# New column layout, with a wider row pitch and per-stage starts, for the split hidden activations and the convolution outputs in the shared SBUF region

A Trainium2 kernel in raw Bass, reviewed for correctness before it was run.

## The reference

~~~python
import math
import jax, jax.numpy as jnp
from jax import lax
import numpy as np
D_MODEL = 1024
BATCH = 1
SEQ = 256
DEPTH = 2
N_MIXERS = 2
N_META = 16
D_FF = 2816
CONV_WIDTH = 3
HEAD_DIM = 64
V_DIM = 2 * HEAD_DIM
N_HEADS = D_MODEL // (2 * HEAD_DIM)
ROT_DIM = HEAD_DIM // 4
ROPE_THETA = 500000.0
Q_BLOCK = 128
FRONT_PAD = Q_BLOCK - N_META
N_CONV_LAYERS = (DEPTH + N_MIXERS - 1) // N_MIXERS
N_ATTN_LAYERS = DEPTH // N_MIXERS
NORM_EPS = 1e-6
SUBLN_EPS = 1e-5
NEG_INF = -1e30
def rms_norm(t, g, eps=NORM_EPS):
    t32 = t.astype(jnp.float32)
    t32 = t32 * lax.rsqrt(jnp.mean(t32 * t32, axis=-1, keepdims=True) + eps)
    return t32.astype(t.dtype) * g.astype(t.dtype)
def swiglu(h, w_gu, w_down):
    g, u = jnp.split(h @ w_gu, 2, axis=-1)
    return (jax.nn.silu(g) * u) @ w_down
def short_conv_mixer(h, w_in, conv_w, w_out):
    b, c, xt = jnp.split(h @ w_in, 3, axis=-1)
    u = c * xt
    u = lax.conv_general_dilated(
        u, conv_w[:, None, :].astype(u.dtype),
        window_strides=(1,), padding=((CONV_WIDTH - 1, 0),),
        dimension_numbers=('NWC', 'WIO', 'NWC'),
        feature_group_count=u.shape[-1])
    return (b * u) @ w_out
def partial_rope(t, cos, sin):
    half = ROT_DIM // 2
    t1 = t[..., :half]
    t2 = t[..., half:ROT_DIM]
    c = cos[None, :, None, None, :]
    s = sin[None, :, None, None, :]
    return jnp.concatenate([t1 * c - t2 * s, t1 * s + t2 * c, t[..., ROT_DIM:]], axis=-1)
def diff_attention_mixer(h, w_qkv, lam_p, subln_g, w_o, lambda_init):
    bsz, seq_len, d = h.shape
    dt = h.dtype
    q, k, v = jnp.split(h @ w_qkv, 3, axis=-1)
    q = q.reshape(bsz, seq_len, N_HEADS, 2, HEAD_DIM)
    k = k.reshape(bsz, seq_len, N_HEADS, 2, HEAD_DIM)
    v = v.reshape(bsz, seq_len, N_HEADS, V_DIM)
    pos = jnp.arange(seq_len, dtype=jnp.float32)
    inv_freq = ROPE_THETA ** (-jnp.arange(0, ROT_DIM, 2, dtype=jnp.float32) / ROT_DIM)
    ang = pos[:, None] * inv_freq[None, :]
    cos = jnp.cos(ang).astype(dt)
    sin = jnp.sin(ang).astype(dt)
    q = partial_rope(q, cos, sin)
    k = partial_rope(k, cos, sin)
    q = jnp.pad(q, ((0, 0), (FRONT_PAD, 0), (0, 0), (0, 0), (0, 0))).transpose(0, 2, 3, 1, 4)
    k = jnp.pad(k, ((0, 0), (FRONT_PAD, 0), (0, 0), (0, 0), (0, 0))).transpose(0, 2, 3, 1, 4)
    v = jnp.pad(v, ((0, 0), (FRONT_PAD, 0), (0, 0), (0, 0))).transpose(0, 2, 1, 3)
    lp = seq_len + FRONT_PAD
    lam32 = lam_p.astype(jnp.float32)
    lam = (jnp.exp(jnp.sum(lam32[0] * lam32[1])) - jnp.exp(jnp.sum(lam32[2] * lam32[3]))
           + lambda_init)
    scale = HEAD_DIM ** -0.5
    outs = []
    for j in range(lp // Q_BLOCK):
        q0, q1 = j * Q_BLOCK, (j + 1) * Q_BLOCK
        qb = q[:, :, :, q0:q1]
        kb = k[:, :, :, :q1]
        vb = v[:, :, :q1]
        s = jnp.einsum('bhcqd,bhckd->bhcqk', qb, kb).astype(jnp.float32) * scale
        qi = jnp.arange(q0, q1)[:, None]
        ki = jnp.arange(q1)[None, :]
        mask = (ki <= qi) & (ki >= FRONT_PAD)
        p = jax.nn.softmax(jnp.where(mask, s, NEG_INF), axis=-1)
        a = p[:, :, 0] - lam * p[:, :, 1]
        outs.append(jnp.einsum('bhqk,bhkv->bhqv', a.astype(dt), vb))
    o = jnp.concatenate(outs, axis=2)[:, :, FRONT_PAD:]
    o = rms_norm(o, subln_g, SUBLN_EPS) * (1.0 - lambda_init)
    o = o.transpose(0, 2, 1, 3).reshape(bsz, seq_len, d)
    return o @ w_o
def first_inputs(seed: int = 0) -> dict:
    key = jax.random.key(seed)
    ks = jax.random.split(key, 20)
    def nrm(k, shape, scale):
        return jax.random.normal(k, shape, jnp.float32) * scale
    def gains(k, shape):
        return 1.0 + nrm(k, shape, 0.02)
    D = D_MODEL
    return {
        'x': nrm(ks[0], (BATCH, SEQ, D), 1.0),
        'meta_tokens': nrm(ks[1], (N_META, D), 1.0),
        'ln_ffn1': gains(ks[2], (DEPTH, 2, D)),
        'ffn1_w_gu': nrm(ks[3], (DEPTH, D, 2 * D_FF), D ** -0.5),
        'ffn1_w_down': nrm(ks[4], (DEPTH, D_FF, D), D_FF ** -0.5),
        'ln_mix': gains(ks[5], (DEPTH, 2, D)),
        'conv_w_in': nrm(ks[6], (N_CONV_LAYERS, D, 3 * D), D ** -0.5),
        'conv_w': nrm(ks[7], (N_CONV_LAYERS, CONV_WIDTH, D), CONV_WIDTH ** -0.5),
        'conv_w_out': nrm(ks[8], (N_CONV_LAYERS, D, D), D ** -0.5),
        'attn_w_qkv': nrm(ks[9], (N_ATTN_LAYERS, D, 3 * D), D ** -0.5),
        'attn_lambda': nrm(ks[10], (N_ATTN_LAYERS, 4, HEAD_DIM), 0.1),
        'attn_subln_g': gains(ks[11], (N_ATTN_LAYERS, V_DIM)),
        'attn_w_o': nrm(ks[12], (N_ATTN_LAYERS, D, D), D ** -0.5),
        'ln_ffn2': gains(ks[13], (DEPTH, 2, D)),
        'ffn2_w_gu': nrm(ks[14], (DEPTH, D, 2 * D_FF), D ** -0.5),
        'ffn2_w_down': nrm(ks[15], (DEPTH, D_FF, D), D_FF ** -0.5),
    }
def first_block(x, meta_tokens, ln_ffn1, ffn1_w_gu, ffn1_w_down, ln_mix,
              conv_w_in, conv_w, conv_w_out, attn_w_qkv, attn_lambda,
              attn_subln_g, attn_w_o, ln_ffn2, ffn2_w_gu, ffn2_w_down):
    bsz = x.shape[0]
    meta = jnp.broadcast_to(meta_tokens.astype(x.dtype)[None], (bsz, N_META, x.shape[-1]))
    h = jnp.concatenate([meta, x], axis=1)
    for i in range(DEPTH):
        f = swiglu(rms_norm(h, ln_ffn1[i, 0]), ffn1_w_gu[i], ffn1_w_down[i])
        h = h + 0.5 * rms_norm(f, ln_ffn1[i, 1])
        hn = rms_norm(h, ln_mix[i, 0])
        j = i // N_MIXERS
        if i % N_MIXERS == 0:
            m = short_conv_mixer(hn, conv_w_in[j], conv_w[j], conv_w_out[j])
        else:
            lambda_init = 0.8 - 0.6 * math.exp(-0.3 * i)
            m = diff_attention_mixer(hn, attn_w_qkv[j], attn_lambda[j],
                                     attn_subln_g[j], attn_w_o[j], lambda_init)
        h = h + rms_norm(m, ln_mix[i, 1])
        f = swiglu(rms_norm(h, ln_ffn2[i, 0]), ffn2_w_gu[i], ffn2_w_down[i])
        h = h + 0.5 * rms_norm(f, ln_ffn2[i, 1])
    return h[:, N_META:]
DEPTH_2 = 1
D_MIX = D_MODEL
GLA_WIDTH = D_MIX // 2
GLA_HEADS = 4
GLA_DK = GLA_WIDTH // 2 // GLA_HEADS
GLA_DV = GLA_WIDTH // GLA_HEADS
GLA_RANK = 16
GLA_TAU = 16.0
GLA_CHUNK = 64
DSA_WIDTH = D_MIX - GLA_WIDTH
DSA_HEADS = 8
DSA_DH = DSA_WIDTH // DSA_HEADS
DSA_PATTERN = ((128, 1), (512, 4), (2048, 16))
DSA_BLOCK = 128
REL_BUCKETS = 32
REL_MAX_DIST = 2048
D_FF_2 = 4 * D_MODEL
EPS = 1e-6
NEG = -1e30
IN_SPLITS = (
    GLA_HEADS * GLA_DK,
    GLA_HEADS * GLA_DK,
    GLA_WIDTH,
    GLA_WIDTH,
    GLA_RANK,
    DSA_WIDTH,
    DSA_WIDTH,
    DSA_WIDTH,
)
D_IN = sum(IN_SPLITS)
def rmsnorm(x, g):
    xf = x.astype(jnp.float32)
    y = xf * lax.rsqrt(jnp.mean(xf * xf, axis=-1, keepdims=True) + EPS)
    return (y * g.astype(jnp.float32)).astype(x.dtype)
def t5_bucket(dist):
    max_exact = REL_BUCKETS // 2
    n = np.maximum(dist, 0)
    large = max_exact + (np.log(np.maximum(n, 1) / max_exact)
                         / math.log(REL_MAX_DIST / max_exact)
                         * (REL_BUCKETS - max_exact)).astype(np.int32)
    large = np.minimum(large, REL_BUCKETS - 1)
    return np.where(n < max_exact, n, large).astype(np.int32)
def gla_mixer(q, k, v, glog):
    B, S, H, dk = q.shape
    dv = v.shape[-1]
    C = GLA_CHUNK
    n = S // C
    f32 = jnp.float32
    q = (q.astype(f32) * dk ** -0.5).reshape(B, n, C, H, dk)
    k = k.astype(f32).reshape(B, n, C, H, dk)
    v = v.astype(f32).reshape(B, n, C, H, dv)
    b = jnp.cumsum(glog.astype(f32).reshape(B, n, C, H, dk), axis=2)
    b_last = b[:, :, -1]
    q_dec = q * jnp.exp(b)
    k_inv = k * jnp.exp(-b)
    k_end = k * jnp.exp(b_last[:, :, None] - b)
    causal = jnp.tril(jnp.ones((C, C), dtype=bool))
    att = jnp.einsum('bnihk,bnjhk->bnhij', q_dec, k_inv)
    att = jnp.where(causal, att, 0.0)
    o_intra = jnp.einsum('bnhij,bnjhv->bnihv', att, v)
    inc = jnp.einsum('bnjhk,bnjhv->bnhkv', k_end, v)
    def step(state, inp):
        decay, upd = inp
        return decay[..., None] * state + upd, state
    _, s_prev = lax.scan(step, jnp.zeros((B, H, dk, dv), f32),
                         (jnp.exp(b_last).swapaxes(0, 1), inc.swapaxes(0, 1)))
    s_prev = s_prev.swapaxes(0, 1)
    o_inter = jnp.einsum('bnihk,bnhkv->bnihv', q_dec, s_prev)
    return (o_intra + o_inter).reshape(B, S, H, dv)
def dilated_branch(q, k, v, rel_bias, window, dilation):
    B, S, H, Dh = q.shape
    L = DSA_BLOCK
    span = window // dilation
    unit = dilation * L
    Sp = -(-S // unit) * unit
    n = Sp // dilation
    nb = n // L
    f32 = jnp.float32
    def to_sub(t):
        t = jnp.pad(t, ((0, 0), (0, Sp - S), (0, 0), (0, 0)))
        return t.reshape(B, n, dilation, H, Dh).transpose(0, 2, 3, 1, 4)
    def band(t):
        tb = jnp.pad(t, ((0, 0), (0, 0), (0, 0), (L, 0), (0, 0))).reshape(B, dilation, H, nb + 1, L, Dh)
        return jnp.concatenate([tb[:, :, :, :-1], tb[:, :, :, 1:]], axis=4)
    qb = to_sub(q).reshape(B, dilation, H, nb, L, Dh)
    kb = band(to_sub(k))
    vb = band(to_sub(v))
    steps = L + np.arange(L)[:, None] - np.arange(2 * L)[None, :]
    in_band = (steps >= 0) & (steps <= span)
    key_idx = np.arange(nb)[:, None, None] * L + np.arange(2 * L)[None, None, :] - L
    mask = jnp.asarray(in_band[None] & (key_idx >= 0))
    bias = jnp.transpose(rel_bias[t5_bucket(steps * dilation)], (2, 0, 1)).astype(f32)
    s = jnp.einsum('bdhcqe,bdhcke->bdhcqk', qb, kb).astype(f32) + bias[:, None]
    s = jnp.where(mask, s, NEG)
    m = jnp.max(s, axis=-1, keepdims=True)
    p = jnp.exp(s - m)
    den = jnp.sum(p, axis=-1, keepdims=True)
    o = jnp.einsum('bdhcqk,bdhcke->bdhcqe', p, vb.astype(f32)) / den
    lse = (m + jnp.log(den))[..., 0]
    o = o.reshape(B, dilation, H, n, Dh).transpose(0, 3, 1, 2, 4).reshape(B, Sp, H, Dh)[:, :S]
    lse = lse.reshape(B, dilation, H, n).transpose(0, 3, 1, 2).reshape(B, Sp, H)[:, :S]
    return o, lse
def dilated_mixer(q, k, v, rel_bias):
    q = q * DSA_DH ** -0.5
    outs, lses = [], []
    for window, dilation in DSA_PATTERN:
        o, lse = dilated_branch(q, k, v, rel_bias, window, dilation)
        outs.append(o)
        lses.append(lse)
    w = jax.nn.softmax(jnp.stack(lses, axis=0), axis=0)
    return jnp.sum(w[..., None] * jnp.stack(outs, axis=0), axis=0)
def second_inputs(seed: int = 0) -> dict:
    key = jax.random.key(seed)
    ks = jax.random.split(key, 16)
    f32 = jnp.float32
    nrm = lambda k, shape, scale: jax.random.normal(k, shape, f32) * scale
    return {
        "x": jax.random.normal(ks[0], (BATCH, SEQ, D_MODEL), f32),
        "attn_norm_g": 1.0 + nrm(ks[1], (DEPTH_2, D_MODEL), 0.02),
        "w_in": nrm(ks[2], (DEPTH_2, D_MODEL, D_IN), D_MODEL ** -0.5),
        "gla_gate_w2": nrm(ks[3], (DEPTH_2, GLA_RANK, GLA_HEADS * GLA_DK), GLA_RANK ** -0.5),
        "gla_gate_b": nrm(ks[4], (DEPTH_2, GLA_HEADS * GLA_DK), 0.1),
        "gla_norm_g": 1.0 + nrm(ks[5], (DEPTH_2, GLA_WIDTH), 0.02),
        "rel_bias": nrm(ks[6], (REL_BUCKETS, DSA_HEADS), 0.1),
        "w_out": nrm(ks[7], (DEPTH_2, D_MIX, D_MODEL), D_MIX ** -0.5),
        "mlp_norm_g": 1.0 + nrm(ks[8], (DEPTH_2, D_MODEL), 0.02),
        "w_ff1": nrm(ks[9], (DEPTH_2, D_MODEL, D_FF_2), D_MODEL ** -0.5),
        "w_ff2": nrm(ks[10], (DEPTH_2, D_FF_2, D_MODEL), D_FF_2 ** -0.5),
        "final_norm_g": 1.0 + nrm(ks[11], (D_MODEL,), 0.02),
    }
def second_block(x, attn_norm_g, w_in, gla_gate_w2, gla_gate_b, gla_norm_g, rel_bias,
              w_out, mlp_norm_g, w_ff1, w_ff2, final_norm_g):
    B, S, _ = x.shape
    split_at = [int(i) for i in np.cumsum(IN_SPLITS)[:-1]]
    h = x
    for l in range(DEPTH_2):
        nx = rmsnorm(h, attn_norm_g[l])
        proj = jnp.einsum('bsd,dp->bsp', nx, w_in[l])
        gq, gk, gv, gr, glow, dq, dk_, dv_ = jnp.split(proj, split_at, axis=-1)
        gate_pre = (jnp.einsum('bsr,rk->bsk', glow, gla_gate_w2[l]) + gla_gate_b[l]).astype(jnp.float32)
        glog = jax.nn.log_sigmoid(gate_pre) / GLA_TAU
        o_a = gla_mixer(gq.reshape(B, S, GLA_HEADS, GLA_DK),
                        gk.reshape(B, S, GLA_HEADS, GLA_DK),
                        gv.reshape(B, S, GLA_HEADS, GLA_DV),
                        glog.reshape(B, S, GLA_HEADS, GLA_DK))
        o_a = o_a * lax.rsqrt(jnp.mean(o_a * o_a, axis=-1, keepdims=True) + EPS)
        o_a = o_a * gla_norm_g[l].astype(jnp.float32).reshape(GLA_HEADS, GLA_DV)
        o_a = o_a.reshape(B, S, GLA_WIDTH) * jax.nn.silu(gr.astype(jnp.float32))
        o_b = dilated_mixer(dq.reshape(B, S, DSA_HEADS, DSA_DH),
                            dk_.reshape(B, S, DSA_HEADS, DSA_DH),
                            dv_.reshape(B, S, DSA_HEADS, DSA_DH),
                            rel_bias).reshape(B, S, DSA_WIDTH)
        mixed = jnp.concatenate([o_a, o_b], axis=-1).astype(h.dtype)
        h = h + jnp.einsum('bsm,md->bsd', mixed, w_out[l])
        nm = rmsnorm(h, mlp_norm_g[l])
        a = jnp.square(jax.nn.relu(jnp.einsum('bsd,df->bsf', nm, w_ff1[l])))
        h = h + jnp.einsum('bsf,fd->bsd', a, w_ff2[l])
    return rmsnorm(h, final_norm_g)
def setup_inputs(seed=0):
    out = dict(first_inputs(seed))
    for name, value in second_inputs(seed + 1).items():
        if name != "x":
            out[name + "_2"] = value
    return out
def reference(
    x, meta_tokens, ln_ffn1, ffn1_w_gu, ffn1_w_down, ln_mix, conv_w_in, conv_w, conv_w_out,
    attn_w_qkv, attn_lambda, attn_subln_g, attn_w_o, ln_ffn2, ffn2_w_gu, ffn2_w_down,
    attn_norm_g_2, w_in_2, gla_gate_w2_2, gla_gate_b_2, gla_norm_g_2, rel_bias_2, w_out_2,
    mlp_norm_g_2, w_ff1_2, w_ff2_2, final_norm_g_2,
):
    x = first_block(
        x, meta_tokens, ln_ffn1, ffn1_w_gu, ffn1_w_down, ln_mix, conv_w_in, conv_w, conv_w_out,
        attn_w_qkv, attn_lambda, attn_subln_g, attn_w_o, ln_ffn2, ffn2_w_gu, ffn2_w_down,
    )
    return second_block(
        x, attn_norm_g_2, w_in_2, gla_gate_w2_2, gla_gate_b_2, gla_norm_g_2, rel_bias_2,
        w_out_2, mlp_norm_g_2, w_ff1_2, w_ff2_2, final_norm_g_2,
    )
_drawn_inputs = setup_inputs
def setup_inputs(seed=0):
    import zlib
    import numpy as np
    out = dict(_drawn_inputs(seed))
    spreads = {}
    factors = {'attn_subln_g': 4.401,
     'ln_ffn2': 2.945,
     'attn_norm_g_2': 5.919,
     'gla_gate_b_2': 5.355,
     'gla_norm_g_2': 21.641,
     'rel_bias_2': 64.294,
     'mlp_norm_g_2': 14.701,
     'final_norm_g_2': 2.677}
    for name, (base, spread) in spreads.items():
        noise = np.random.default_rng([zlib.crc32(name.encode()), seed]).standard_normal(out[name].shape)
        drawn = base * np.exp(spread * noise) if base else spread * noise
        out[name] = __import__('jax').numpy.asarray(drawn.astype(out[name].dtype))
    for name, factor in factors.items():
        out[name] = (out[name] * factor).astype(out[name].dtype)
    return out
~~~

## The kernel before

This version passed the check below.

Parts that the change does not touch are left out, as marked.

~~~python
import math
from contextlib import ExitStack
import numpy as np
import concourse.bass as bass
from concourse import mybir
F32 = mybir.dt.float32
F32R = mybir.dt.float32r
BF16 = mybir.dt.bfloat16
ALU = mybir.AluOpType
ACT = mybir.ActivationFunctionType
AX = mybir.AxisListType
P = 128
D = 1024
KD = D // P
META = 16
SEQ = 256
T = META + SEQ
D_FF = 2816
KF = D_FF // P
D_FF2 = 4096
KF2 = D_FF2 // P
HEADS = 8
QT = SEQ // P
LAMBDA_INIT = 0.8 - 0.6 * math.exp(-0.3 * 1)
NORM_EPS, SUBLN_EPS = 1e-6, 1e-5
NEG = -1e30
ROT_HALF = 8
GLA_HEADS, GLA_CHUNK, GLA_TAU = 4, 64, 16.0
LN_EXP_SET = "natural_log_exp_and_others"
GU_T, DN_T, TRI_T, PROJ_T, FF_T = 2 * KD, KF, 3 * KD, 2 * KD, 2 * KD
RAW, SPLIT = 4, 2
PIECES = ((0, 1), (1, 2), (2, 4), (4, 6), (6, 8))
GROUPS = 4
GROUP = P // GROUPS
SLOT = TRI_T * P
GU_N, DN_N, TRI_N, PROJ_N, FF1_N, FF2_N = KF, KD, KD, KD // 2, KF2 // 2, 2 * KD
STREAM = [
# ... lines 38 to 46 left out
FIRST = {}
WIDTH = []
# ... lines 49 to 51 left out
BLOCKS = len(WIDTH)
COL = {}
_at = 0
for _name, _n in [("ffn1_pre0", 8), ("ffn1_post0", 8), ("mix_pre0", 8), ("mix_post0", 8), ("ffn2_pre0", 8),
                  ("ffn2_post0", 8), ("ffn1_pre1", 8), ("ffn1_post1", 8), ("mix_pre1", 8), ("mix_post1", 8),
                  ("ffn2_pre1", 8), ("ffn2_post1", 8), ("attn_norm", 8), ("mlp_norm", 8),
                  ("conv_w", 24), ("subln", 1), ("gla_norm", 4), ("lambda", 4)]:
    COL[_name] = _at
    _at += _n
PARAMS = _at
OUT_TILES = ([(k, m) for k in range(KD - 1) for m in range(6)] + [(k, 6) for k in range(4)]
             + [(KD - 1, m) for m in range(6)] + [(k, 6) for k in range(4, KD)] + [(k, 7) for k in range(KD)])
SWAP = [*range(ROT_HALF, 2 * ROT_HALF), *range(ROT_HALF), *range(2 * ROT_HALF, 32)]
# ... lines 65 to 95 left out
def two_blocks(nc, w, params_h, squares, rope_mask, onehot, weight, w_glow, gate_w, rel_bias, final_gain, out):
    with ExitStack() as ctx:
        def sb(name, shape, dt=F32, at=ctx):
            return at.enter_context(nc.sbuf_tensor(name, shape, dt))
        def sem(name):
            return ctx.enter_context(nc.semaphore(name))
# ... lines 102 to 108 left out
        par, h = par_h[:, 0:PARAMS], par_h[:, PARAMS:].rearrange("p (k t) -> p k t", k=KD)
        fx_flat = fx[:, :, :].rearrange("p k t -> p (k t)")
        gain_tok = fx_flat[:, 0:D].rearrange("p (b c) -> p b c", b=2)
        tok_squares = fx_flat[:, D:2 * D].rearrange("p (b c) -> p b c", b=2)
        out_tok = par_h[:, PARAMS:PARAMS + 2 * D].rearrange("p (t b c) -> p t b c", t=QT, b=2)
        eps_col = sb("eps_col", [P, 1])[:, :]
        subln_eps_col = sb("subln_eps_col", [P, 1])[:, :]
        sq3 = sb("sq3", [P, 3 * P])
        ident, upto, after = (sq3[:, P * i:P * (i + 1)] for i in range(3))
        ones = sb("ones", [P, P])
        r0 = sb("r0", [P, T])
        rstd = sb("rstd", [P, T])
        rstd_sq = sb("rstd_sq", [P, T])
        small = sb("small", [P, 32])
        with ExitStack() as s:
            hid = [sb(f"hid{i}", [P, 2 * SEQ], at=s) for i in range(2)]
        with ExitStack() as s:
            gate = [sb(f"gate{i}", [P, T], at=s) for i in range(2)]
            up = [sb(f"up{i}", [P, T], at=s) for i in range(2)]
        with ExitStack() as s:
            d_s0 = sb("d_s0", [P, 2, 3 * P], at=s)
        with ExitStack() as s:
            square = [sb(f"square{i}", [P, T], at=s) for i in range(2)]
            sumsq = sb("sumsq", [P, T], at=s)
            scaled = [sb(f"scaled{i}", [P, T], at=s) for i in range(2)]
        with ExitStack() as s:
            h_sum = sb("h_sum", [P, T], at=s)
        sb("shared_by_all", [P, 5 * T])
        with ExitStack() as s:
            hid_hi = sb("hid_hi", [P, KF2 * SEQ], F32R, at=s)
            hid_lo = sb("hid_lo", [P, KF2 * SEQ], F32R, at=s)
        with ExitStack() as s:
            y_hi = sb("y_hi", [P, KD, T], F32R, at=s)
            y_lo = sb("y_lo", [P, KD, T], F32R, at=s)
            cv_c = sb("cv_c", [P, T], at=s)
            cv_u = sb("cv_u", [P, T + 2], at=s)
            cv_a = sb("cv_a", [P, T], at=s)
            cv_b = sb("cv_b", [P, T], at=s)
            cv_y = sb("cv_y", [P, T], at=s)
        with ExitStack() as s:
            q_rot = [sb(f"q_rot{i}", [P, SEQ], at=s) for i in range(2)]
            k_rot = [sb(f"k_rot{i}", [P, T], at=s) for i in range(2)]
            v_tok = sb("v_tok", [P, HEADS, 3, P], at=s)
            v_sb = [sb(f"v_sb{i}", [P, T], at=s) for i in range(2)]
            q_sb = [sb(f"q_sb{i}", [P, SEQ], at=s) for i in range(2)]
            k_sb = [sb(f"k_sb{i}", [P, T], at=s) for i in range(2)]
            tabs = sb("tabs", [P, 2 * T + P], at=s)
            cos_t, sin_t, mask = tabs[:, 0:T], tabs[:, T:2 * T], tabs[:, 2 * T:]
            mask_bf = sb("mask_bf", [P, QT, P], BF16, at=s)
            ident_bf = sb("ident_bf", [P, P], BF16, at=s)
            rope_s = sb("rope_s", [P, T], at=s)
            rope_c = sb("rope_c", [P, T], at=s)
            with ExitStack() as s2:
                out_sq = sb("out_sq", [P, KD, SEQ], at=s2)
            s_exp = sb("s_exp", [P, 2, 2, 2, T], at=s)
            a_sb = sb("a_sb", [P, 2, T], at=s)
            a_tok = sb("a_tok", [P, 5, P], at=s)
            o_sq = sb("o_sq", [P, QT, P], at=s)
            o_sb = [sb(f"o_sb{i}", [P, QT, P], at=s) for i in range(2)]
            o_ss = [sb(f"o_ss{i}", [P, QT], at=s) for i in range(2)]
            o_ms = [sb(f"o_ms{i}", [P, QT], at=s) for i in range(2)]
            o_r0 = [sb(f"o_r0{i}", [P, QT], at=s) for i in range(2)]
            o_r = [sb(f"o_r{i}", [P, QT], at=s) for i in range(2)]
            z_hi = sb("z_hi", [P, HEADS, SEQ], F32R, at=s)
            z_lo = sb("z_lo", [P, HEADS, SEQ], F32R, at=s)
        with ExitStack() as s:
# ... lines 175 to 208 left out
        GQ, GK, GV, GR = 0, 2, 4, 8
        DQ, DK, DV = 12, 13, 14
        g_ke = proj[:, GV:GV + 2, :]
        g_att = proj[:, GQ:GQ + 4, :].rearrange("p a s -> p (a s)").rearrange("p (n i) -> p n i", n=8)
        by_dist_dram = nc.dram_tensor("by_dist_dram", [HEADS, 512], F32, kind="Internal").ap()
        ps = ctx.enter_context(nc.psum_tensor("ps", [P, 8, 512], F32))
        SUM = 6
# ... lines 216 to 250 left out
        scores_done, max_step, exp_ready, rs_step, a_step, a_turned, a_tok_ready, o_done = (
            sem("scores_done"), sem("max_step"), sem("exp_ready"), sem("rs_step"), sem("a_step"),
            sem("a_turned"), sem("a_tok_ready"), sem("o_done"))
        o_squared, sub_step, sub_ln, sub_r0_ready, o_scaled, o_turned, out_hi_ready, out_lo_ready = (
            sem("o_squared"), sem("sub_step"), sem("sub_ln"), sem("sub_r0_ready"), sem("o_scaled"),
            sem("o_turned"), sem("out_hi_ready"), sem("out_lo_ready"))
        low_ready, glow_ready = sem("low_ready"), sem("glow_ready")
        mix_part, dv_turned, dv_ready = sem("mix_part"), sem("dv_turned"), sem("dv_ready")
        mix_loaded, mix_zeroed, proj_copied = sem("mix_loaded"), sem("mix_zeroed"), sem("proj_copied")
        dist_done, dist_ready, dist_stored, bias_loaded = (
            sem("dist_done"), sem("dist_ready"), sem("dist_stored"), sem("bias_loaded"))
        g_pe, g_act, g_dve, g_pool = sem("g_pe"), sem("g_act"), sem("g_dve"), sem("g_pool")
        n_squared, n_summed, n_ms_ready, n_ln, n_r0_ready, n_step, n_spread, o_gated, o_normed = (
            sem("n_squared"), sem("n_summed"), sem("n_ms_ready"), sem("n_ln"), sem("n_r0_ready"), sem("n_step"),
            sem("n_spread"), sem("o_gated"), sem("o_normed"))
        d_scores, d_biased, d_max_step, d_exp, d_p_step, d_turned, d_pt_ready, d_o_done, mixed = (
            sem("d_scores"), sem("d_biased"), sem("d_max_step"), sem("d_exp"), sem("d_p_step"), sem("d_turned"),
            sem("d_pt_ready"), sem("d_o_done"), sem("mixed"))
        gain_loaded, tok_done, tok_sq_ready, tok_bias_ready, tok_ms_ready, tok_r0_ready, tok_step, tok_rstd_ready = (
            sem("gain_loaded"), sem("tok_done"), sem("tok_sq_ready"), sem("tok_bias_ready"), sem("tok_ms_ready"),
            sem("tok_r0_ready"), sem("tok_step"), sem("tok_rstd_ready"))
        tok_gained, out_ready, act_out_ready, stored = sem("tok_gained"), sem("out_ready"), sem("act_out_ready"), sem("stored")
        GU_CREDIT, F_CREDIT, CV_CREDIT = 4, 4, 2
        SUB = [("ffn", "ffn1_pre0", "ffn1_post0", 0), ("conv", "mix_pre0", "mix_post0", None),
               ("ffn", "ffn2_pre0", "ffn2_post0", 1), ("ffn", "ffn1_pre1", "ffn1_post1", 2),
               ("attn", "mix_pre1", "mix_post1", None), ("ffn", "ffn2_pre1", "ffn2_post1", 3)]
        ENTER = ["gu0", "conv_in", "gu1", "gu2", "qkv", "gu3", "mix_in", "ff1"]
        STATE_BANK = (6, 7, 5)
        APART = (0, 1, 2, 3, 5)
        TO_GU = (1, 2)
        AHEAD = 4
        IN_THIRDS = (1, 4, 6)
        FIRST_SQUARES = 4
        SCORE_BANK, TURN_BANK, D_OUT_BANK = 2, 4, 5
        MIX_BANK = (0, 1, 6, 7)
        O_BANK, MEAN_BANK, SPREAD_BANK = 6, 5, 4
        VALUE_BANK = {1: 3}
        TOK_BANK = 4
        def tok_bank(t, b):
            return ps[:, TOK_BANK + 2 * t + b, :]
        def tok_col(name, n):
            at = 4 * ("sum", "bias", "ms", "r0", "step", "rstd").index(name) + n
            return small[:, at:at + 1]
        def out_piece(t, b):
            return out[t * P:(t + 1) * P, b * 512:(b + 1) * 512], out_tok[:, t, b, :]
        def w_piece(q):
            a, b = PIECES[q]
            slot = a // (KD // 2)
            return slot, slice((a - slot * KD // 2) * 4 * P, (b - slot * KD // 2) * 4 * P)
        def piece(tiles, q):
            slot, cols = w_piece(q)
            return tiles[slot][:, cols]
        def h_piece(q):
            a, b = PIECES[q]
            cols = slice(PARAMS + a * T if a > 0 else 0, PARAMS + b * T)
            return par_h[:, cols], params_h[:, cols]
        def piece_sem(pieces, block, q):
            slot, _ = w_piece(q)
            whole = PIECES[q][1] % (KD // 2) == 0
            return (block, slot + 1) if whole else (pieces, q + 1 - slot)
        def order(q):
            return [2, 3, 4, 5, 6, 7, 0, 1] if q - 1 in APART else list(range(KD))
        def apart_banks(u):
            return (AHEAD, 0) if u in TO_GU else (0, AHEAD)
        def entry_at(q, s):
# ... lines 316 to 351 left out
        def _(sp):
            for name, count, tiles in STREAM:
                n0 = FIRST[name]
                def load(i, j):
                    slot = (n0 + j) % RAW
                    if not (isinstance(i, int) and n0 + i < RAW):
                        sp.wait_ge(lo_ready, i + (n0 - RAW + 1))
                    src = w[name][i, :, :] if isinstance(i, int) else w[name][bass.ds(i, 1), :, :].rearrange("a p c -> (a p) c")
                    sp.dma_start(w_raw[slot][:, 0:tiles * P], src).then_inc(landed[slot], 16)
                if n0 == 0:
# ... lines 362 to 377 left out
        def _(pool):
# ... lines 379 to 398 left out
            pool.wait_ge(dist_stored, 16)
            toeplitz = bass.AP(tensor=by_dist_dram.tensor, offset=P, ap=[[1, P], [512, HEADS], [1, SEQ]])
            pool.dma_start(bias[:, :, :], toeplitz).then_inc(bias_loaded, 16)
            pool.wait_ge(g_dve, 4)
# ... lines 403 to 410 left out
        def _(act):
            def split_hi(n, j, width):
                act.wait_ge(landed[j], (n // 4 + 1) * 16 if isinstance(n, int) else n * 4 + (16 - 4 * j))
                if not (isinstance(n, int) and n < SPLIT):
                    act.wait_ge(block_used, n - (SPLIT - 1))
                act.activation(w_hi[j % SPLIT][:, 0:width], w_raw[j][:, 0:width], ACT.Copy).then_inc(hi_ready, 1)
            def first_hi(q):
                act.wait_ge(piece_landed[q], 16)
# ... lines 419 to 475 left out
                    act.activation(x_hi[:, k, c0:T], h[:, k, c0:T], ACT.Copy, scale=par[:, g:g + 1])\
                       .then_inc(x_hi_ready, 1)
                    if 0 < q < 7:
                        h_square(q, n, c0)
                if q in IN_THIRDS:
                    last_third_hi(q)
                if q == 0:
                    for k in range(FIRST_SQUARES, KD):
                        h_square(0, k, c0)
                if q == 7:
                    second_hi(7)
                    for k in range(KD):
                        h_square(7, k, c0)
            def take_out(u, m, j, c0, gain):
                if u > 0 or m > 0:
                    act.wait_ge(sumsq_ready, KD * u + m)
                last = isinstance(m, int) and m == KD - 1
                if last:
                    last_square(square[j % 2], ps[:, j, :], c0)
                    post_root(u, c0)
                else:
                    act.activation(square[j % 2][:, c0:T], ps[:, j, c0:T], ACT.Square).then_inc(f_sq_ready, 1)
                g = par[:, bass.ds(m + COL[gain], 1)]
                act.activation(fx[:, m if isinstance(m, int) else bass.ds(m, 1), c0:T], ps[:, j, c0:T],
                               ACT.Copy, scale=g).then_inc(f_ready, 1)
            def hidden(name, f, c0):
                n0, width = FIRST[name], T - c0
                def silu(i, j):
                    act.wait_ge(gu_scaled, i * 2 + (2 * KF * f + 1 + GU_CREDIT))
                    act.activation(gate[j % 2][:, 0:width], gate[j % 2][:, 0:width], ACT.Silu).then_inc(act_ready, 1)
                def hidden_hi(i, j):
                    act.wait_ge(hid_ready, i + (KF * f + 1))
                    act.activation(hid_hi[:, bass.ds(i * T + c0, width)], up[j % 2][:, 0:width], ACT.Copy)\
                       .then_inc(hid_hi_ready, 1)
                def step(i, j):
                    if not isinstance(i, int) or i > 1:
                        next_hi(name, GU_N, i, j)
                    silu(i, j)
                    hidden_hi(i - 1, (j + 3) % 4)
                silu(0, 0)
                step(1, 1)
                loop(act, GU_N, step, first=2, peel=2)
                hidden_hi(GU_N - 1, (GU_N - 1) % 4)
            def parts_apart(u, c0, gain):
                for k in range(2):
                    g = COL[gain] + k
                    act.activation(x_hi[:, k, c0:T], h[:, k, c0:T], ACT.Copy, scale=par[:, g:g + 1]).then_inc(apart_hi, 1)
                act.wait_ge(f_ready, KD * u + 2 + F_CREDIT)
                for k in range(2):
                    g = COL[gain] + k
                    act.activation(x_hi[:, 6 + k, c0:T], fx[:, k, c0:T], ACT.Copy, scale=par[:, g:g + 1]).then_inc(apart_hi, 1)
            def out_projection(name, count, per, u, c0, gain, next_gain):
                n0 = FIRST[name]
                def step(i, j):
                    act.wait_ge(block_used, i + (n0 + 1))
                    for s in range(per):
                        take_out(u, i * per + s, (j * per + s) % 4, c0, gain)
                    next_hi(name, count, i, j)
                    if u in APART and i == 1:
                        parts_apart(u, c0, next_gain)
                loop(act, count - 1, step, peel=1)
                for s in range(per):
                    m = (count - 1) * per + s
                    if s < per - 1:
                        act.wait_ge(conv_half, 1)
# ... lines 541 to 543 left out
            def convolution():
# ... lines 545 to 553 left out
                def step(i, j, last=False):
# ... lines 555 to 559 left out
                    act.activation(cv_a[:, :], cv_u[:, 0:T], ACT.Copy,
                                   scale=par[:, bass.ds(i + COL["conv_w"], 1)]).then_inc(cv_a_ready, 1)
                    if last:
                        out_hi_half(1)
                    act.wait_ge(cv_y_ready, i + 1)
                    act.activation(y_hi[:, i, :], cv_y[:, :], ACT.Copy).then_inc(cv_hi_ready, 1)
                loop(act, TRI_N - 1, step, peel=1)
                step(TRI_N - 1, (TRI_N - 1) % 4, last=True)
# ... lines 568 to 788 left out
            def wide_hidden():
                def step(i, j):
                    if not isinstance(i, int) or i > 1:
                        next_hi("ff1", FF1_N, i, j)
                    act.wait_ge(hid_ready, i + (4 * KF + 1))
                    act.activation(hid_hi[:, bass.ds(i * 2 * SEQ, 2 * SEQ)], hid[j % 2][:, :], ACT.Copy)\
                       .then_inc(hid_hi_ready, 1)
                step(0, 0)
# ... lines 797 to 871 left out
        def _(dve):
            def split_lo(n, j, width):
                dve.wait_ge(hi_ready, n + 1)
                dve.tensor_tensor(w_lo[j % SPLIT][:, 0:width], w_raw[j][:, 0:width],
                                  w_hi[j % SPLIT][:, 0:width].bitcast(F32), ALU.subtract).then_inc(lo_ready, 1)
            def next_lo(name, count, i, j):
                n0 = FIRST[name]
# ... lines 879 to 1022 left out
                for n in range(KD + 2):
                    if n < KD:
                        k = order(u + 1)[n]
                        if k == KD - 1:
                            dve.wait_ge(f_ready, KD * (u + 1) + F_CREDIT)
                        if n >= 2:
                            dve.wait_ge(h_ready, KD * u + n - 1)
                        dve.tensor_tensor(scaled[n % 2][:, c0:T], fx[:, k, c0:T], rstd[:, c0:T], ALU.mult)\
                           .then_inc(scaled_ready, 1)
                    if n >= 2:
                        lo_part(u + 1, n - 2, c0, gain)
                    if n < KD:
                        dve.wait_ge(scaled_ready, KD * u + n + 1)
                        dve.scalar_tensor_tensor(out=h[:, k, c0:T], in0=scaled[n % 2][:, c0:T], scalar=factor,
                                                 in1=h[:, k, c0:T], op0=ALU.mult, op1=ALU.add).then_inc(h_ready, 1)
            def hidden(name, f, c0):
                width = T - c0
                def take(i, j):
                    dve.wait_ge(block_used, 2 if isinstance(i, int) and i == 0 and f == 0 else i + (FIRST[name] + 1))
                    if not isinstance(i, int) or i >= 2:
                        dve.wait_ge(hid_lo_ready, i + (KF * f - 1))
                    bank = AHEAD if isinstance(i, int) and i == 0 else 2 * (j % 2)
                    dve.tensor_tensor(gate[j % 2][:, 0:width], rstd[:, c0:T], ps[:, bank, c0:T], ALU.mult)\
                       .then_inc(gu_scaled, 1)
                    dve.tensor_tensor(up[j % 2][:, 0:width], rstd[:, c0:T], ps[:, bank + 1, c0:T], ALU.mult)\
                       .then_inc(gu_scaled, 1)
                def times_gate(i, j):
                    t = up[j % 2][:, 0:width]
                    dve.wait_ge(act_ready, i + (KF * f + 1))
                    dve.wait_ge(gu_scaled, i * 2 + (2 * KF * f + 2 + GU_CREDIT))
                    dve.tensor_tensor(t, t, gate[j % 2][:, 0:width], ALU.mult).then_inc(hid_ready, 1)
                def hidden_lo(i, j):
                    at = i * T + c0
                    dve.wait_ge(hid_hi_ready, i + (KF * f + 1))
                    dve.tensor_tensor(hid_lo[:, bass.ds(at, width)], up[j % 2][:, 0:width],
                                      hid_hi[:, bass.ds(at, width)].bitcast(F32), ALU.subtract).then_inc(hid_lo_ready, 1)
                def step(i, j):
                    take(i, j)
                    times_gate(i - 1, (j + 3) % 4)
                    if not isinstance(i, int) or i > 1:
                        next_lo(name, GU_N, i, j)
                    hidden_lo(i - 1, (j + 3) % 4)
                if f in (1, 2):
                    dve.wait_ge(apart_added, 2 * APART.index(f) + 2)
                    take(0, 0)
                    take(1, 1)
                    half_lo(name, 3, 0)
                    half_lo(name, 3, 1)
                    times_gate(0, 0)
                    hidden_lo(0, 0)
                else:
                    take(0, 0)
                    next_lo(name, GU_N, 1, 1)
                    step(1, 1)
                loop(dve, GU_N, step, first=2, peel=2)
                times_gate(GU_N - 1, (GU_N - 1) % 4)
                hidden_lo(GU_N - 1, (GU_N - 1) % 4)
            def add_square(u, m, par_, c0):
                dve.wait_ge(f_sq_ready, m + (KD * u + 1))
                dve.wait_ge(sumsq_ready, m + (KD * u + 1))
                dve.tensor_tensor(sumsq[:, c0:T], sumsq[:, c0:T], square[par_][:, c0:T], ALU.add).then_inc(sumsq_ready, 1)
            def out_projection(name, count, per, u, c0, next_gain):
                if u > 0:
                    dve.wait_ge(h_ready, KD * u)
                dve.wait_ge(hid_lo_ready, 1)
# ... lines 1088 to 1097 left out
            def convolution():
# ... lines 1099 to 1109 left out
                def step(i, j, last=False):
                    b = 3 * (j % 2)
                    w1 = par[:, bass.ds(i + (COL["conv_w"] + KD), 1)]
                    w2 = par[:, bass.ds(i + (COL["conv_w"] + 2 * KD), 1)]
                    dve.wait_ge(block_used, i + (FIRST["conv_in"] + 1))
                    if isinstance(i, int) and i == 0:
# ... lines 1116 to 1136 left out
                    dve.wait_ge(cv_hi_ready, i + 1)
                    dve.tensor_tensor(y_lo[:, i, :], cv_y[:, :], y_hi[:, i, :].bitcast(F32), ALU.subtract)\
                       .then_inc(cv_lo_ready, 1)
                loop(dve, TRI_N - 1, step, peel=1)
                step(TRI_N - 1, (TRI_N - 1) % 4, last=True)
            def lam():
                c = COL["lambda"]
                dve.tensor_tensor(small[:, 0:2], par[:, c:c + 4:2], par[:, c + 1:c + 4:2], ALU.mult).then_inc(lam_step, 1)
            def heads():
# ... lines 1146 to 1489 left out
            def wide_hidden():
                def step(i, j):
# ... lines 1492 to 1503 left out
                    dve.wait_ge(hid_hi_ready, i + (4 * KF + 1))
                    dve.tensor_tensor(hid_lo[:, bass.ds(i * 2 * SEQ, 2 * SEQ)], t,
                                      hid_hi[:, bass.ds(i * 2 * SEQ, 2 * SEQ)].bitcast(F32), ALU.subtract)\
                       .then_inc(hid_lo_ready, 1)
                step(0, 0)
# ... lines 1509 to 1581 left out
        def _(pe):
            def product(out_ap, slot, t0, tiles, hi, lo, start=True, stop=True, before=None, step=1):
                for k in range(tiles):
                    if before:
                        before(k)
                    cols = slice((t0 + k) * P, (t0 + k + 1) * P)
                    first, last = start and k == 0, stop and k == tiles - 1
                    pe.matmul(out_ap, w_hi[slot][:, cols], hi(k), start=first, stop=False)
                    pe.matmul(out_ap, w_hi[slot][:, cols], lo(k), start=False, stop=False)
                    mm = pe.matmul(out_ap, w_lo[slot][:, cols], hi(k), start=False, stop=last)
                return mm
            def x_parts(c0):
                return (lambda k: x_hi[:, k, c0:T]), (lambda k: x_lo[:, k, c0:T])
            def split_ready(n0, i):
                pe.wait_ge(lo_ready, i + (n0 + 1))
# ... lines 1597 to 1661 left out
            def opening_blocks():
                outs = [ps[:, bank, 0:T] for bank in (AHEAD, AHEAD + 1, 2, 3)]
                for k in range(KD):
                    slot = k // (KD // 2)
                    tile_at = lambda s: slice((k % (KD // 2) * 4 + s) * P, (k % (KD // 2) * 4 + s + 1) * P)
                    for i, (a, b) in enumerate(PIECES):
                        if k == a:
# ... lines 1669 to 1681 left out
            def hidden(name, f, q, c0):
                n0 = FIRST[name]
                hi, lo = x_parts(c0)
                if q == 0:
                    opening_blocks()
# ... lines 1687 to 1690 left out
                def step(i, j):
                    if isinstance(i, int) and i == 2:
                        pe.wait_ge(gate_lo_ready, f + 1)
                    else:
                        split_ready(n0, i)
                    if not isinstance(i, int) or i >= 3:
                        pe.wait_ge(gu_scaled, i * 2 + (2 * KF * f + 2))
                    product(ps[:, 2 * (j % 2), c0:T], j % 2, 0, KD, hi, lo)
                    if isinstance(i, int) and i == 2:
                        split_ready(n0, i)
                    product(ps[:, 2 * (j % 2) + 1, c0:T], j % 2, KD, KD, hi, lo).then_inc(block_used, 1)
                def fourth(out, s):
                    for k in range(KD):
                        cols = slice((s * KD + k) * P, (s * KD + k + 1) * P)
                        pe.matmul(out, w_hi[1][:, cols], hi(k), start=k == 0, stop=False)
                        pe.matmul(out, w_hi[1][:, cols], lo(k), start=False, stop=False)
                    pe.wait_ge(lo_ready if s else left_fourth, n0 + 4 if s else f)
                    for k in range(KD):
                        cols = slice((s * KD + k) * P, (s * KD + k + 1) * P)
                        mm = pe.matmul(out, w_lo[1][:, cols], hi(k), start=False, stop=k == KD - 1)
                    return mm
                if q - 1 in TO_GU:
                    pe.wait_ge(apart_scaled, 2 * (APART.index(q - 1) + 1))
                    step(2, 2)
                    pe.wait_ge(hi_ready, n0 + 4)
                    pe.wait_ge(gu_scaled, 2 * KF * f + 8)
                    fourth(ps[:, 2, c0:T], 0)
                    fourth(ps[:, 3, c0:T], 1).then_inc(block_used, 1)
                    loop(pe, GU_N, step, first=4)
                else:
                    step(2, 2)
                    loop(pe, GU_N, step, first=3)
            def down(name, f, u, c0):
                n0 = FIRST[name]
                hi = lambda k: hid_hi[:, k * T + c0:(k + 1) * T]
                lo = lambda k: hid_lo[:, k * T + c0:(k + 1) * T]
                def step(i, j):
                    split_ready(n0, i)
                    pe.wait_ge(f_ready, i + (KD * u + 1))
                    before = (lambda k: pe.wait_ge(hid_lo_ready, KF * f + k + 1) if k >= KF - 4 else None) if j == 0 else None
                    product(ps[:, j, c0:T], j % 2, 0, KF, hi, lo, before=before).then_inc(block_used, 1)
                loop(pe, DN_N, step)
            def keep_warm(u):
                warm = y_hi[:, 0, :] if u == 1 else z_hi[:, 0, :] if u == 4 else hid_hi[:, first_col(u):T]
                for _ in range(4 if u in APART else 22):
                    pe.matmul(ps[:, 2 if u in APART else 5, 0:warm.shape[-1]], warm[:, 0:P], warm, start=True, stop=True)
            def sum_squares(u, c0):
                pe.wait_ge(sumsq_ready, KD * (u + 1))
                for bank, a, b in halves(c0):
                    pe.matmul(ps[:, bank, a:b], ones[:, :], sumsq[:, a:b], start=True, stop=False)
                for i, (bank, a, b) in enumerate(halves(c0)):
                    if i:
                        pe.wait_ge(f_sq_ready, KD * (u + 1))
                    else:
                        pe.wait_ge(half_sq_ready, u + 1)
                    last = out_sq[:, KD - 1, a - META:b - META] if u == 4 else square[(KD - 1) % 2][:, a:b]
                    pe.matmul(ps[:, bank, a:b], ones[:, :], last, start=False, stop=True).then_inc(sumsq_summed if i else half_summed, 1)
                if u in APART:
                    products_apart(u)
                keep_warm(u)
            def products_apart(u):
                split_ready(FIRST[ENTER[u + 1]], 0)
                pe.wait_ge(apart_lo, 4 * (APART.index(u) + 1))
                pe.wait_ge(f_ready, KD * u + 7 + F_CREDIT)
                for part, (bank, at) in enumerate(zip(apart_banks(u), (0, 6))):
                    for k in range(2):
                        for s in range(2):
                            cols, c = slice((s * KD + k) * P, (s * KD + k + 1) * P), entry_at(u + 1, s)
                            o, hi, lo = ps[:, bank + s, 0:T - c], x_hi[:, at + k, c:T], x_lo[:, at + k, c:T]
                            pe.matmul(o, w_hi[0][:, cols], hi, start=k == 0, stop=False)
                            pe.matmul(o, w_hi[0][:, cols], lo, start=False, stop=False)
                            mm = pe.matmul(o, w_lo[0][:, cols], hi, start=False, stop=part == 1 and k == 1)
                mm.then_inc(apart_done, 1)
            def convolution(q):
                n0 = FIRST["conv_in"]
                hi, lo = x_parts(0)
                first_block(q, n0, [(ps[:, s, 0:T], 0) for s in range(3)])
                def step(i, j):
# ... lines 1769 to 1775 left out
                    for s in range(3):
                        if isinstance(i, int) and i == 2 and s == 1:
                            split_ready(n0, i)
                        mm = product(ps[:, b + s, 0:T], j % 2, s * KD, KD, hi, lo)
                    mm.then_inc(block_used, 1)
                second_block(q, n0, [ps[:, 3 + s, 0:T] for s in range(3)], 0, late=True)
                loop(pe, TRI_N, step, first=2)
                pe.wait_ge(cv_u_ready, TRI_N - 1 + CV_CREDIT)
            def first_outputs(name, hi, lo, ready, chunks, c0):
                for k in chunks:
                    if k == 0:
                        split_ready(FIRST[name], 0)
                    pe.wait_ge(ready[0], ready[1] + k + 1)
                    for s in range(2):
                        cols, o = slice((s * KD + k) * P, (s * KD + k + 1) * P), ps[:, s, c0:T]
                        pe.matmul(o, w_hi[0][:, cols], hi(k), start=k == 0, stop=False)
                        pe.matmul(o, w_hi[0][:, cols], lo(k), start=False, stop=False)
                        mm = pe.matmul(o, w_lo[0][:, cols], hi(k), start=False, stop=k == KD - 1)
                    if k == KD - 1:
                        mm.then_inc(block_used, 1)
            def out_projection(name, u, hi, lo, sem_, base, c0):
                n0 = FIRST[name]
                for i in range(1, PROJ_N):
                    split_ready(n0, i)
                    pe.wait_ge(sem_, base + 2 * i + 2)
                    for s in range(2):
                        mm = product(ps[:, (2 * i + s) % 4, c0:T], i % 2, s * KD, KD, hi, lo)
                        if s == 0 and i == PROJ_N - 1:
                            mm.then_inc(conv_half, 1)
                    mm.then_inc(block_used, 1)
            def heads(q):
                n0 = FIRST["qkv"]
                def part(i, s):
                    c0 = META if s == 1 else 0
                    hi, lo = x_parts(c0)
                    bank = VALUE_BANK.get(i, 0) if s == 0 else s
                    if s == 0 and 2 <= i < HEADS:
# ... lines 1813 to 1819 left out
                    else:
                        pe.wait_ge(part_copied, 2 * (i - 1) + s)
                    product(ps[:, bank, 0:T - c0], i % 2, s * KD, KD, hi, lo).then_inc(block_used if s == 2 else part_done, 1)
                def turn_value(i):
                    v = v_sb[i % 2]
# ... lines 1825 to 1938 left out
            def mixers(q):
                n0 = FIRST["mix_in"]
                hi, lo = x_parts(META)
                def part(i, s):
                    if s == 0:
                        split_ready(n0, i)
                    pe.wait_ge(proj_copied, 9 if i == 4 and s < 2 else 3 * i + s - 1)
                    product(ps[:, dense_bank(i, s), 0:SEQ], i % 2, s * KD, KD, hi, lo).then_inc(mix_part if s < 2 else block_used, 1)
                for i in range(4):
                    if i == 0:
# ... lines 1949 to 1952 left out
                    else:
# ... lines 1954 to 1958 left out
                        for s in range(3):
                            if i == 2 and s == 1:
                                split_ready(n0, i)
                            mm = product(ps[:, 3 * (i % 2) + s, 0:SEQ], i % 2, s * KD, KD, hi, lo)
                        mm.then_inc(block_used, 1)
                    if i == 1:
# ... lines 1965 to 2149 left out
            def wide_hidden(q):
                n0 = FIRST["ff1"]
                hi, lo = x_parts(META)
                first_block(q, n0, [(ps[:, AHEAD + s, 0:SEQ], META) for s in range(2)])
                pe.wait_ge(h_ready, 7 * KD)
                second_block(q, n0, [ps[:, 2, 0:SEQ], ps[:, 3, 0:SEQ]], META, late=True)
                def step(i, j):
# ... lines 2157 to 2159 left out
                    for s in range(2):
                        mm = product(ps[:, 2 * (j % 2) + s, 0:SEQ], j % 2, s * KD, KD, hi, lo)
                    mm.then_inc(block_used, 1)
                for i in (2, 3):
                    step(i, i)
                loop(pe, FF1_N, step, first=4)
            def wide_down():
# ... lines 2167 to 2171 left out
                def token_tile(i, kk, t, b):
                    slot, at = i % 2, (2 * i + kk) * SEQ + t * P
                    hi, lo, cols = hid_hi[:, at:at + P], hid_lo[:, at:at + P], slice(kk * D + b * 512, kk * D + (b + 1) * 512)
                    pe.matmul(tok_bank(t, b), hi, w_hi[slot][:, cols], start=False, stop=False)
                    pe.matmul(tok_bank(t, b), hi, w_lo[slot][:, cols], start=False, stop=False)
                    return pe.matmul(tok_bank(t, b), lo, w_hi[slot][:, cols], start=False, stop=i == FF2_N - 1 and kk == 1)
                for i in range(FF2_N - 1):
                    split_ready(n0, i)
# ... lines 2180 to 2195 left out
            for u, (kind, pre, post, f) in enumerate(SUB):
# ... lines 2197 to 2200 left out
                elif kind == "conv":
                    convolution(u)
                    y_parts = (lambda k: y_hi[:, k, :]), (lambda k: y_lo[:, k, :])
                    first_outputs("conv_out", *y_parts, (cv_lo_ready, 0), range(KD), 0)
                    out_projection("conv_out", u, *y_parts, f_ready, KD * u, 0)
# ... lines 2206 to 2221 left out
def kernel(**inputs):
# ... lines 2223 to 2225 left out
    ks = range(KD)
    rows = lambda n: [k * P for k in range(n)]
    def swiglu_in(w):
        return blocks_of(w, [[(r, i * P) for r in rows(KD)] + [(r, D_FF + i * P) for r in rows(KD)] for i in range(KF)])
# ... lines 2230 to 2269 left out
    dram = lambda name, v: nc.dram_tensor(name, v.shape, F32, kind="ExternalInput").ap()
    w = {name: dram(f"w_{name}", v) for name, v in arrays.items()}
    s = {name: dram(name, v) for name, v in small.items()}
    out = nc.dram_tensor("out", (SEQ, D), F32, kind="ExternalOutput").ap()
# ... lines 2274 to 2278 left out
~~~

## The change

The hidden activations of the four first-block FFNs, and the convolution output, move from a packed pitch of `T` = 272 columns to a pitch of 320. Each FFN gets its own starting column from `HID_FIRST`, and the convolution rows start at column 40 of their pitch. A helper `hid_at(f, k, c0)` gives the address to the ScalarE writer, the VectorE writer and the TensorE reader, so all three stay in step. Arithmetic, semaphores and the second block's wide FFN layout are unchanged.

~~~diff
--- before.py
+++ after.py
@@ -137,10 +137,10 @@
         with ExitStack() as s:
             hid_hi = sb("hid_hi", [P, KF2 * SEQ], F32R, at=s)
             hid_lo = sb("hid_lo", [P, KF2 * SEQ], F32R, at=s)
         with ExitStack() as s:
-            y_hi = sb("y_hi", [P, KD, T], F32R, at=s)
-            y_lo = sb("y_lo", [P, KD, T], F32R, at=s)
+            y_hi = sb("y_hi", [P, KD, 320], F32R, at=s)[:, :, 40:40 + T]
+            y_lo = sb("y_lo", [P, KD, 320], F32R, at=s)[:, :, 40:40 + T]
             cv_c = sb("cv_c", [P, T], at=s)
             cv_u = sb("cv_u", [P, T + 2], at=s)
             cv_a = sb("cv_a", [P, T], at=s)
             cv_b = sb("cv_b", [P, T], at=s)
@@ -279,8 +279,11 @@
         APART = (0, 1, 2, 3, 5)
         TO_GU = (1, 2)
         AHEAD = 4
         IN_THIRDS = (1, 4, 6)
+        HID_ROW, HID_FIRST = 320, (0, 56, 24, 40)
+        def hid_at(f, k, c0):
+            return HID_FIRST[f] + k * HID_ROW + c0
         FIRST_SQUARES = 4
         SCORE_BANK, TURN_BANK, D_OUT_BANK = 2, 4, 5
         MIX_BANK = (0, 1, 6, 7)
         O_BANK, MEAN_BANK, SPREAD_BANK = 6, 5, 4
@@ -504,9 +507,9 @@
                     act.wait_ge(gu_scaled, i * 2 + (2 * KF * f + 1 + GU_CREDIT))
                     act.activation(gate[j % 2][:, 0:width], gate[j % 2][:, 0:width], ACT.Silu).then_inc(act_ready, 1)
                 def hidden_hi(i, j):
                     act.wait_ge(hid_ready, i + (KF * f + 1))
-                    act.activation(hid_hi[:, bass.ds(i * T + c0, width)], up[j % 2][:, 0:width], ACT.Copy)\
+                    act.activation(hid_hi[:, bass.ds(hid_at(f, i, c0), width)], up[j % 2][:, 0:width], ACT.Copy)\
                        .then_inc(hid_hi_ready, 1)
                 def step(i, j):
                     if not isinstance(i, int) or i > 1:
                         next_hi(name, GU_N, i, j)
@@ -1051,9 +1054,9 @@
                     dve.wait_ge(act_ready, i + (KF * f + 1))
                     dve.wait_ge(gu_scaled, i * 2 + (2 * KF * f + 2 + GU_CREDIT))
                     dve.tensor_tensor(t, t, gate[j % 2][:, 0:width], ALU.mult).then_inc(hid_ready, 1)
                 def hidden_lo(i, j):
-                    at = i * T + c0
+                    at = hid_at(f, i, c0)
                     dve.wait_ge(hid_hi_ready, i + (KF * f + 1))
                     dve.tensor_tensor(hid_lo[:, bass.ds(at, width)], up[j % 2][:, 0:width],
                                       hid_hi[:, bass.ds(at, width)].bitcast(F32), ALU.subtract).then_inc(hid_lo_ready, 1)
                 def step(i, j):
@@ -1721,10 +1724,10 @@
                     step(2, 2)
                     loop(pe, GU_N, step, first=3)
             def down(name, f, u, c0):
                 n0 = FIRST[name]
-                hi = lambda k: hid_hi[:, k * T + c0:(k + 1) * T]
-                lo = lambda k: hid_lo[:, k * T + c0:(k + 1) * T]
+                hi = lambda k: hid_hi[:, hid_at(f, k, c0):hid_at(f, k, T)]
+                lo = lambda k: hid_lo[:, hid_at(f, k, c0):hid_at(f, k, T)]
                 def step(i, j):
                     split_ready(n0, i)
                     pe.wait_ge(f_ready, i + (KD * u + 1))
                     before = (lambda k: pe.wait_ge(hid_lo_ready, KF * f + k + 1) if k >= KF - 4 else None) if j == 0 else None
~~~

## The check

The check is the build for the chip, then a run in the instruction-level simulator with its race detector on. The run must end, and the outputs must be finite and agree with the reference within bounds. The ways it can end:

A. it passes
B. a data race: two accesses to the same memory (SBUF, PSUM or DRAM) that nothing orders, a PSUM bank conflict among them
C. a semaphore race: a wait that different increments can meet, or an increment or clear that is not ordered with a wait and can change what the wait sees
D. deadlock or hang: instructions wait on each other for ever, whether the build finds the cycle, the simulator stops, or the run times out
E. NaN or inf turns up in an output or on the way
F. wrong values: finite, but they differ from the reference by more than the check allows
G. a read of memory that was never written or still holds another tile's data, or an access out of bounds
H. the build refuses the kernel: no space, an operand or instruction that the hardware rules do not allow, or a check of the builder such as low-precision accumulation
I. the chip stops the program with an error

## The review, before the run

**Address agreement.** ACT writes `hid_hi[:, bass.ds(hid_at(f, i, c0), width)]` with `width = T - c0`. DVE uses the same start for `hid_lo` and for its read of `hid_hi`. PE reads `hid_at(f, k, c0):hid_at(f, k, T)`, which is also `T - c0` columns from the same start. Rows are 272 wide on a pitch of 320, so they never overlap. `f` is in scope in all three functions. The wide FFN keeps its own `i * 2 * SEQ` layout on both sides.

**Bounds.** The largest end is f = 1: 56 + 21·320 + 272 = 7048, inside `KF2 * SEQ` = 8192. Each y tensor is 8·320 = 2560 columns. The conv overlay ends near column 6482, far below the 16384 columns of the hidden pair, so the region does not grow. Every start is a multiple of 4 bytes, as F32R needs.

**Dynamic indices.** `HID_FIRST[f] + k * HID_ROW + c0` adds an int to a loop expression. `i + (KF * f + 1)` in `hidden_hi` already does that. `y_hi` is now an AP instead of a handle, but `y_hi[:, i, :]`, `.bitcast(F32)` and `warm.shape[-1]` are all AP operations. `par` is already a sliced AP indexed with `bass.ds`.

**Semaphores.** No wait or increment changes. The `before` wait on `hid_lo_ready` still covers the same row numbers.

**Reuse between stages.** For f = 1, the first `hid_hi` write needs `hid_ready`. That needs DVE's `take`, which waits on `block_used` from the first gate/up block. PE runs in order, so the conv output projection and `keep_warm(1)`, which reads `y_hi[:, 0, :]`, are finished by then. Conv writes after f = 0 follow the same chain through the `conv_in` block. The `cv_*` buffers move from column 4352 up to about 5714, to column 5120 up to about 6482. They shared bytes with hidden rows before and still do.

**`keep_warm`, not converted.** It still reads `hid_hi[:, first_col(u):T]`, no longer exactly row 0.
- u = 0 starts at column 0 and is unchanged.
- u = 2 reads columns 0–40 left by f = 0, 40–56 left by `y_hi`, and then f = 1.
- u = 3 reads columns 0–24 from f = 0 and then f = 2.
- u = 5, if `first_col` is `META`, reads columns 16–56 left by `q_rot[0]`. The current row starts at 40 + 16 = 56.

All of these bytes were written and are finite. Their writers were ordered before PE by `hid_lo_ready`, `cv_lo_ready` or the attention score waits. The products land in a scratch bank that later real products start over. The remaining doubt is that `q_rot` is F32 and is read through an F32R tensor, or that a checker objects to another tensor's bytes. These are fixed overlapping allocations with no release event, so neither seems likely.

**Newly covered columns.** This deserves the least trust. `hid_hi` used to reach column 5984 and now reaches about 7048. `hid_lo` reaches 15240 instead of 14176. By summing the attention allocations, `tabs` is 5728–6400, `mask_bf` 6400–6528, `ident_bf` 6528–6592 and `rope_s`/`rope_c` 6592–7136.

`tabs` overlapped row 21 before, so its load must already wait for the third FFN. `mask_bf` comes from `tabs`, and the rope scratch follows the QKV products. `ident_bf` would be overwritten if it were filled during setup, but its place in the attention overlay suggests it is filled at attention time. `s_exp`/`out_sq` start at 7136, above every new `hid_hi` row. `z_hi`/`z_lo` already overlapped `hid_lo`, and their order comes from the same chain. A second-block constant loaded during the last first-block FFN could also collide; those lines are not shown.

**Numerics.** The same values go through the same operations in the same order.

Chances: A 0.67, B 0.12, C 0.01, D 0.01, E 0.02, F 0.06, G 0.06, H 0.04, I 0.01.

Forecast: A

## The result

The version read memory that it had not written, or went out of bounds.

~~~text
RuntimeError: Attempt to read data for sbuf tensor hid_hi (id: 40) accessed memory that's potentially conflicting with
  - y_hi (line 99, 
~~~

## The repair

A later version passed the same check. Against the failing version:

~~~diff
--- before.py
+++ after.py
@@ -1728,19 +1728,19 @@
                 hi = lambda k: hid_hi[:, hid_at(f, k, c0):hid_at(f, k, T)]
                 lo = lambda k: hid_lo[:, hid_at(f, k, c0):hid_at(f, k, T)]
                 def step(i, j):
                     split_ready(n0, i)
                     pe.wait_ge(f_ready, i + (KD * u + 1))
                     before = (lambda k: pe.wait_ge(hid_lo_ready, KF * f + k + 1) if k >= KF - 4 else None) if j == 0 else None
                     product(ps[:, j, c0:T], j % 2, 0, KF, hi, lo, before=before).then_inc(block_used, 1)
                 loop(pe, DN_N, step)
             def keep_warm(u):
-                warm = y_hi[:, 0, :] if u == 1 else z_hi[:, 0, :] if u == 4 else hid_hi[:, first_col(u):T]
+                warm = y_hi[:, 0, :] if u == 1 else z_hi[:, 0, :] if u == 4 else hid_hi[:, hid_at(SUB[u][3], 0, first_col(u)):hid_at(SUB[u][3], 0, T)]
                 for _ in range(4 if u in APART else 22):
                     pe.matmul(ps[:, 2 if u in APART else 5, 0:warm.shape[-1]], warm[:, 0:P], warm, start=True, stop=True)
             def sum_squares(u, c0):
                 pe.wait_ge(sumsq_ready, KD * (u + 1))
                 for bank, a, b in halves(c0):
                     pe.matmul(ps[:, bank, a:b], ones[:, :], sumsq[:, a:b], start=True, stop=False)
                 for i, (bank, a, b) in enumerate(halves(c0)):
                     if i:
                         pe.wait_ge(f_sq_ready, KD * (u + 1))
~~~

## Why

The change moves row 0 of the hidden activations, and one reader of that row keeps the old address. The two writers (ScalarE for `hid_hi`, VectorE for `hid_lo`) and the `down` products all use `hid_at`. `keep_warm` does not:

`warm = y_hi[:, 0, :] if u == 1 else z_hi[:, 0, :] if u == 4 else hid_hi[:, first_col(u):T]`

Under the packed layout row k began at `i * T + c0`, so row 0 occupied columns `c0` to `T`. If `first_col(u)` equals `c0`, which lines left out define, `first_col(u):T` was exactly the row the current FFN had just written. After the change row 0 begins at `HID_FIRST[f] + c0`, with `HID_FIRST` = (0, 56, 24, 40).

`hid_hi` and `y_hi` are the first tensors of two sibling `with ExitStack() as s:` groups after `shared_by_all`. They therefore appear to share a base address, and the message confirms that they overlap. The order on TensorE is then as follows.

- u = 0 (f = 0): row 0 is columns 0–271, so the unchanged read still fits. `y_hi` has not been written yet.
- u = 1: the convolution writes `y_hi` row 0 at columns 40–311, because of the slice `[:, :, 40:40 + T]`. `keep_warm(1)` reads `y_hi` by its own name.
- u = 2 (f = 1): with `c0` = 0, ScalarE writes `hid_hi` row 0 at 56 + 0·320 = 56 up to 327. `keep_warm(2)` reads up to column 271, starting from `first_col(2)`. Columns 0–39 were last written through `hid_hi` by f = 0. Columns 40–55 were last written through `y_hi`. Columns 56–271 are current.

So 16 columns, 64 bytes per partition, are read under the name `hid_hi` while they hold `y_hi` data. That fits the message: a read "for sbuf tensor hid_hi" that meets memory "potentially conflicting with" `y_hi`. The 16 columns are inside the read for any `first_col(2)` of 40 or less.

No other printed reader of `hid_hi` can produce this. `down` reads `T - c0` columns from `hid_at(f, k, c0)`, the same columns that were written, and `hidden_lo` uses the writer's own start. The second block's readers stay inside the columns that its `wide_hidden` writes. At u = 3, row 0 begins at 24 and covers 40–55 again. At u = 5, `q_rot[0]` has replaced those bytes. By this arithmetic, taking the last writer of each column, `y_hi` can be met only at u = 2.

The repair changes only the `hid_hi` arm of the `warm` line, to `hid_at(SUB[u][3], 0, first_col(u)):hid_at(SUB[u][3], 0, T)`. `SUB[u][3]` is f: 0, 1, 2, 3 for u = 0, 2, 3, 5. For u = 1 and 4 it is `None`, but those arms are taken earlier. For f = 1 the read becomes columns 56–327, all written by the current FFN. The order is already there: the first `down` step waits on `hid_lo_ready` for the last four rows, which are written after row 0, and `hidden_lo` itself waits on `hid_hi_ready`.

This is a cure, since the read now falls on the data it was meant to use. The `z_hi` and `y_hi` arms, the matmul line and the `sum_squares` lines around it are unchanged. The rest of the layout change (`hid_at`, the pitch of 320, the shifted `y_hi` and `y_lo`) stays in the passing version and was not at fault.

Not settled: the message is cut off and names no instruction, so u = 2 is derived, not printed. Whether u = 3 and u = 5 would have been refused in turn was not run. Nor is it shown whether the checker works by last writer or by a tensor's whole extent, in which case columns 0–39 would count too.

## On a chip

Probably only the checker objects. By the code, the stray columns at u = 2 hold finite `y_hi` values of the same dtype, written before TensorE passed its `cv_lo_ready` waits, and the warm-up product goes to the same scratch bank as in the passing versions. No chip run is shown.

## The review in hindsight

The review found the unconverted reader and worked out the right columns: "u = 2 reads columns 0–40 left by f = 0, 40–56 left by `y_hi`, and then f = 1." It then closed the point on value and order: the bytes were written, finite and ordered, and the result is discarded. That part still stands, but it does not answer whether a tensor may be read over bytes that belong to another tensor.

The step that went wrong is "These are fixed overlapping allocations with no release event, so neither seems likely." The conclusion was assumed. The allocations are made with `at.enter_context(nc.sbuf_tensor(name, shape, dt))` inside `with ExitStack() as s:`, so each group's space is given back when its block ends, while the kernel is being built, and the next group is laid over it. That no release happens during the run does not make the groups one tensor. `hid_hi` and `y_hi` are distinct tensors laid over one address range, and ownership of a byte is therefore a real question.

The layout arithmetic, set beside the check's outcome G ("still holds another tile's data"), was enough to suspect the fault before any run. The old read matched row 0 if `first_col(u)` is `c0`, while the new row 0 for f = 1 starts at 56. The review gave G 0.06 and named the newly covered columns as the place of least trust, when the reader it had already listed as "not converted" deserved that label.

## What to carry to other kernels

When a buffer's pitch or start changes, list every expression that indexes it, including warm-up or dummy reads whose results are thrown away, and route each through the new address helper. For overlaid tensors, work out for each read which tensor last wrote each column. A read that is harmless in value can still fail the check if part of it holds another tensor's data.
